# A change to a kernel

A Trainium2 kernel in raw Bass. Each change is traced through the code before it is run; then its result is given, and at the end why.

## The inputs

From the reference program:

~~~python
D_MODEL = 1024
BATCH = 1
SEQ = 256
DEPTH = 4
N_MIXERS = 3
N_A = (DEPTH + 2) // 3
N_B = (DEPTH + 1) // 3
N_C = DEPTH // 3
ATTN_GROUPS = ((128, 1), (512, 4), (2048, 16))
N_GROUPS = len(ATTN_GROUPS)
HEADS_PER_GROUP = 16
HEAD_DIM = 64
ROT_DIM = HEAD_DIM // 4
ROPE_THETA = 500000.0
QKV_WIDTH = 3 * N_GROUPS * HEADS_PER_GROUP * HEAD_DIM
ATTN_OUT_WIDTH = HEADS_PER_GROUP * HEAD_DIM
SC_WIDTH = 3
CONF_CONV_WIDTH = 31
FFN_DIM = 2816
FFN_CONV_WIDTH = 3
EPS_RMS = 1e-6
EPS_LN = 1e-5
NEG_INF = -1e30
DEPTH_2 = 1
N_META = 16
A_HEADS = 4
A_DK = 64
A_DV = 2 * A_DK
B_HEADS = 4
B_DQ = 128
B_DC = 256
B_DV = 128
IDX_HEADS = 8
IDX_DIM = 64
IDX_TOPK_MAX = 256
REL_BUCKETS = 32
REL_MAX_DIST = 128
N_BIAS_HEADS = A_HEADS + B_HEADS
D_FF = 2816
Q_BLOCK = 128
EPS = 1e-6
A_SCALE = A_DK ** -0.5
B_SCALE = B_DC ** -0.5
N_IN = sum(IN_SIZES)
IN_SPLITS = [int(v) for v in np.cumsum(IN_SIZES)[:-1]]
D_MIX = A_HEADS * A_DV + B_HEADS * B_DV
_drawn_inputs = setup_inputs
def setup_inputs(seed=0):
    out = dict(first_inputs(seed))
    for name, value in second_inputs(seed + 1).items():
        if name != "x":
            out[name + "_2"] = value
    return out
def setup_inputs(seed=0):
    import zlib
    import numpy as np
    out = dict(_drawn_inputs(seed))
    spreads = {}
    factors = {'cc_b_pw1': 7.819,
     'cc_b_dw': 3.794,
     'cc_ln_b': 7.971,
     'cc_b_pw2': 4.695,
     'rel_bias_2': 5.611,
     'ffn1_norm_2': 8.0,
     'mix_norm_2': 7.46,
     'a_q_norm_2': 8.0,
     'a_k_norm_2': 8.0,
     'a_lambda_q2_2': 26.448,
     'a_lambda_k2_2': 22.84,
     'a_subln_2': 200.0,
     'b_kv_norm_2': 8.0,
     'b_q_norm_2': 8.0,
     'ffn2_norm_2': 23.109,
     'a_lambda_q1_2': 8.0,
     'a_lambda_k1_2': 8.0}
    for name, (base, spread) in spreads.items():
        noise = np.random.default_rng([zlib.crc32(name.encode()), seed]).standard_normal(out[name].shape)
        drawn = base * np.exp(spread * noise) if base else spread * noise
        out[name] = __import__('jax').numpy.asarray(drawn.astype(out[name].dtype))
    for name, factor in factors.items():
        out[name] = (out[name] * factor).astype(out[name].dtype)
    return out
~~~

## The kernel

This version passes the check below. Parts that the changes do not touch are left out, as marked.

~~~python
import math
from contextlib import ExitStack
import numpy as np
import concourse.bass as bass
from concourse import mybir
F32 = mybir.dt.float32
F32R = mybir.dt.float32r
BF16 = mybir.dt.bfloat16
I32 = mybir.dt.int32
ALU = mybir.AluOpType
ACT = mybir.ActivationFunctionType
AX = mybir.AxisListType.X
P = 128
SEQ = 256
META = 16
TW = SEQ + META
D = 1024
KD = D // P
FF = 2816
KF = FF // P
# ... lines 21 to 28 left out
HEADS = 16
HD = 64
# ... lines 31 to 44 left out
C_MASK = C_CAUSAL + TW
C_END = C_MASK + 1024
def constants():
# ... lines 48 to 68 left out
    for par in range(2):
        at = C_MASK + par * 512
        same = 2 * p + par
        every = np.concatenate([2 * p, 2 * p + 1])
        for keys, window, dil in ((every, 128, 1), (same, 512, 4), (same, 2048, 16)):
# ... lines 74 to 80 left out
    def __init__(self, kind, n, kts, src, c0=META, w=SEQ, gain=0, bias=None, scale=1.0, layer=0, no=0):
        self.kind, self.n, self.kts, self.src = kind, n, kts, src
        self.spb = len(kts)
        self.c0, self.w = c0, w
        self.gain, self.bias, self.scale, self.layer, self.no = gain, bias, scale, layer, no
        self.s0, self.off, self.base, self.before, self.prev, self.nxt = 0, 0, {}, None, None, None
# ... lines 87 to 103 left out
    for name, rows in param_rows():
# ... lines 105 to 110 left out
def build(nc, A, out):
    col, at = {}, 0
    for name, rows in param_rows():
# ... lines 114 to 137 left out
        kind = l % 3
# ... lines 139 to 183 left out
    for ph in phases:
        ph.s0 = s
        ph.off = int(ph.ko and previous is None and count["post"] > 0)
        ph.base = dict(count)
        ph.before = previous
# ... lines 189 to 203 left out
        ph.follows = None
        if ph.kind in ("add", "postnorm"):
# ... lines 206 to 210 left out
        if ph.kind in ("ffn_in", "swiglu"):
# ... lines 212 to 217 left out
        if ph.kind in ("attention", "sc_b", "cc_mid"):
            count["hid"] += KD
        if ph.kind in ("sc_b", "cc_mid"):
            count["hh"] += KD
        if ph.kind in ("ffn_in", "cc_in", "swiglu", "sc_b"):
            count["sc"] += 4 * ph.n
    norm = None
    for ph, after in zip(phases, phases[1:]):
        ph.follows, after.prior, ph.next = after.kind, ph, after
    for ph in phases:
        norm = ph if ph.kind == "prenorm" else norm
        ph.norm = norm
# ... lines 230 to 233 left out
    for prev, ph in zip(streams, streams[1:]):
        prev.nxt, ph.prev = ph, prev
    final = Phase("end", 0, [], None)
    final.base, final.before = count, previous
    n_par_loads = par_loads()
    with ExitStack() as ctx:
# ... lines 240 to 252 left out
        def region(nbytes):
            at = where[0]
# ... lines 255 to 258 left out
        R_M = region(2 * KD * TILE)
        R_H = region(2 * KF * TILE)
        R_Q = region(48 * SEQ * 4)
# ... lines 262 to 273 left out
        qk = put("qk", [P, 48, SEQ], R_Q)
# ... lines 275 to 278 left out
        prob = put("prob", [P, 4, 512], R_M)
        probT = put("probT", [P, 2, 512], R_M + 8 * D)
# ... lines 281 to 313 left out
        par = sb("par", [P, n_par])
        gain0 = sb("gain0", [P, KD])
        ident = sb("ident", [P, P])
        identb = sb("identb", [P, P], BF16)
# ... lines 318 to 321 left out
        maskb = sb("maskb", [P, 1024], BF16)
# ... lines 323 to 328 left out
        nmax, rsum, rinv = cols1[:, 24:28], cols1[:, 28:32], cols1[:, 32:36]
# ... lines 330 to 348 left out
        ps = ctx.enter_context(nc.psum_tensor("ps", [P, 8, 512], F32))
# ... lines 350 to 378 left out
        tap_ready, silu_ready, hid_mul, hid_hi_ready, hid_ready = (
            sem("tap_ready"), sem("silu_ready"), sem("hid_mul"), sem("hid_hi_ready"), sem("hid_ready"))
        tab_ready, rope_in, rope_mid, rope_ready = sem("tab_ready"), sem("rope_in"), sem("rope_mid"), sem("rope_ready")
        scores_done, max_ready, exp_ready, rinv_ready, prob_ready = (
            sem("scores_done"), sem("max_ready"), sem("exp_ready"), sem("rinv_ready"), sem("prob_ready"))
        prob_turned = sem("prob_turned")
        probT_ready = [sem(f"probT_ready{x}") for x in range(2)]
        o_done, o_hi = sem("o_done"), sem("o_hi")
# ... lines 387 to 541 left out
        def rel_copies(act, ph):
            if ph in gaps:
                for k in rel_heads[gaps.index(ph)]:
                    act.wait_ge(rel_done, k + 1)
                    act.copy(skew_stage[:, k, 0:SKEW - 1], ps[:, k % 4, 0:SKEW - 1]).then_inc(skew_ready, 1)
# ... lines 547 to 558 left out
        def mix2_scalar(act, B):
# ... lines 560 to 567 left out
            act.activation(rq_std, ps[:, 6, 0:8], ACT.Sqrt, bias=eps_q).then_inc(rq_root, 1)
            load_table(act, ACT.Exp)
            for k, (k0, kn) in enumerate(KT):
                act.wait_ge(ct_done, k + 1)
                act.copy(c_tok[0:kn, k, :], ps[0:kn, (4, 5, 7)[k], 0:256]).then_inc(ct_copied, 1)
# ... lines 573 to 583 left out
            def high_b(n):
                q, head = unit(n)
                act.wait_ge(pr_done, n - 7)
                act.copy(hid_hi[:, 4 + head, q * P:(q + 1) * P], ps[:, 7, 0:P]).then_inc(ob_hi, 1)
# ... lines 588 to 593 left out
            for n in range(16):
# ... lines 595 to 598 left out
                act.copy(turned2[n % 2][:, 0:(2 + q) * P], ps[:, 4 + n % 2, 0:(2 + q) * P]).then_inc(t2_copied, 1)
# ... lines 600 to 603 left out
                if n >= 9:
                    act.wait_ge(o2_done, n)
                    act.copy(olT[(n - 1) % 2], ps[:, 6, 0:2 * P]).then_inc(ol_copied, 1)
# ... lines 607 to 616 left out
            act.copy(olT[1], ps[:, 6, 0:2 * P]).then_inc(ol_copied, 1)
            high_b(14)
            high_b(15)
        def mix2_vector(dve, B, link):
            def select(step):
                for q in range(2):
# ... lines 623 to 628 left out
                    if step == 0:
                        dve.tensor_tensor(acc, acc, causal[:, TW - w:TW], ALU.add).then_inc(sel_step, 1)
# ... lines 631 to 636 left out
            def row_max(n):
# ... lines 638 to 640 left out
                if n < 8:
                    dve.tensor_reduce(s2_negmax[b], ps[:, 2 * b:2 * b + 2, 0:w], AX, ALU.max, negate=True).then_inc(s2_max, 1)
# ... lines 643 to 646 left out
                dve.scalar_tensor_tensor(out=s, in0=ps[:, 2 * b, 0:w], scalar=rq[:, n - 8:n - 7], in1=bsel[:, n - 8, 0:w],
                                         op0=ALU.mult, op1=ALU.add).then_inc(s2_biased, 1)
                dve.wait_ge(s2_biased, n - 7)
                dve.tensor_reduce(s2_negmax[b][:, 0:1], s, AX, ALU.max, negate=True).then_inc(s2_max, 1)
# ... lines 651 to 686 left out
            for n in range(16):
# ... lines 688 to 693 left out
                else:
                    dve.wait_ge(ix_used, n)
                    dve.scalar_tensor_tensor(out=acc, in0=relu[n % 4][:, 0:w], scalar=wgt, in1=acc,
                                             op0=ALU.mult, op1=ALU.add).then_inc(ix_used, 1)
# ... lines 698 to 704 left out
            for n in range(16):
# ... lines 706 to 716 left out
                if n == 9:
                    dve.wait_ge(oa_sq, 8)
                    dve.tensor_scalar(oa_std, oa_sum, 1.0 / P, 1e-6 * OA_SCALE ** 2, ALU.mult, ALU.add).then_inc(oa_var, 1)
# ... lines 720 to 734 left out
        def mix2_tensor(pe, B):
            pe.wait_ge(drained_a, B["da"])
            pe.wait_ge(drained_b, B["db"])
            for n in range(16):
# ... lines 739 to 741 left out
                rows = slice((head % 2) * HD, (head % 2 + 1) * HD)
                pe.matmul(ps[:, n % 4, 0:KEYS[q]], z[rows, 12 + head // 2, META + q * P:META + (q + 1) * P],
                          z[rows, 18, 0:KEYS[q]], start=True, stop=True).then_inc(ix_done, 1)
# ... lines 745 to 759 left out
            def scores(n):
# ... lines 761 to 764 left out
                if n < 8:
                    for m in range(2):
                        pe.matmul(ps[:, 2 * b + m, 0:w], ident[:], rel2[:, head, TW - w:TW], start=True, stop=False,
                                  skip_group_check=True)
                    for m in range(2):
                        rows = slice(m * HD, (m + 1) * HD)
# ... lines 771 to 863 left out
        def _(sp):
# ... lines 865 to 880 left out
            for ph in phases:
                if not ph.n:
                    continue
                if ph.kind == "ckv":
                    sp.wait_ge(skew_stored[0], 16)
                    sp.wait_ge(skew_stored[1], 16)
                    sp.wait_ge(tile_done, ph.prior.base["t"])
# ... lines 888 to 892 left out
                if ph.prev is rel_phase:
                    sp.wait_ge(hid_ready, rel_phase.base["hid"])
# ... lines 895 to 906 left out
                if ph.kind == "out":
                    if ph.bias is not None:
                        sp.wait_ge(h_ready, 4 * ph.base["post"])
                        sp.dma_start(b_row[:], ph.bias.to_broadcast([P, D])).then_inc(bias_row_landed, 16)
# ... lines 911 to 915 left out
                    sp.wait_ge(hid_ready, ph.base["hid"])
# ... lines 917 to 939 left out
        def _(act):
# ... lines 941 to 945 left out
            act.copy(gain0[:], ps[:, 0, 0:KD]).then_inc(par_ready, 1)
# ... lines 947 to 950 left out
            def first_params():
                for j in range(2):
                    act.wait_ge(par_turned, j + 2)
                    w = min(512, n_par - 512 * j)
                    act.copy(par[:, 512 * j:512 * j + w], ps[:, 4 + j, 0:w]).then_inc(par_ready, 1)
                act.wait_ge(lam_done, 1)
                act.activation(lexp, ps[:, 6, 0:2], ACT.Exp).then_inc(lam_exp, 1)
            def first_casts():
                act.wait_ge(const_landed, 32)
                act.wait_ge(ident_landed, 32)
                act.copy(identb[:], ident[:]).then_inc(consts_cast, 1)
                act.copy(maskb[:], mask_f[:]).then_inc(consts_cast, 1)
            def split_hi(ph, i, j):
# ... lines 964 to 966 left out
                if ph.kind == "out" and j == 1:
                    act.copy(o[:, 0:2, :], src[:, 0:2, :]).then_inc(hi_half, 1)
                    o, src = o[:, 2:, :], src[:, 2:, :]
                act.copy(o, src).then_inc(hi_ready, 1)
            def first_slab_hi(out):
                act.wait_ge(raw2_landed, 16 * (out.base["post"] + 1))
                act.wait_ge(hid_ready, out.base["hid"])
                act.copy(w2_by[out.nxt.kind][0][:], raw2[:]).then_inc(hi2_ready, 1)
# ... lines 975 to 987 left out
            act.copy(first[0][:, 0:4, :], first[1][:, 0:4, :]).then_inc(hi_half, 1)
            act.wait_ge(par_ready, 1)
            for ph in phases:
                B = ph.base
                if ph.kind == "prenorm" and ph.before is None:
                    n, w = B["pre"], ph.w
                    if n:
                        rel_copies(act, ph.prior)
                    if n:
                        act.wait_ge(lo2_ready, B["post"])
                    for k in range(KD):
                        act.wait_ge(turned, KD * B["tok"] + k + 1)
                        g = par[:, ph.gain + k:ph.gain + k + 1] if n else gain0[:, k:k + 1]
                        o, src = a_hi[:, k, 0:w], turned_h(k, w)
                        if ph.follows == "qk":
                            o, src = halves(o), by_parity(src)
                        act.activation(o, src, ACT.Copy, scale=g).then_inc(ahi_ready, 1)
                        if w == TW:
                            act.copy(h[:, k, :], turned_h(k, w)).then_inc(hT_ready, 1)
                        if not n and k == 1:
                            act.wait_ge(raw_landed[0], 16)
                            act.copy(first[0][:, 4:, :], first[1][:, 4:, :]).then_inc(hi_ready, 1)
# ... lines 1010 to 1015 left out
                    act.activation(hstd[:, 0:2], hms, ACT.Sqrt, bias=eps_rms).then_inc(hstd_ready, 1)
                    if w == TW:
# ... lines 1018 to 1021 left out
                        act.activation(hstd[0:META, 2:3], hsum[0:META, 4:5], ACT.Sqrt, bias=eps_rms[0:META], scale=1.0 / D
# ... lines 1023 to 1029 left out
                    act.copy(rpre[:, 0:w], ps[:, 7, 0:w]).then_inc(row_ready, 1)
                    if not ph.dense.off:
                        first_casts()
                elif ph.kind == "prenorm":
                    n, c0, w = B["pre"], ph.c0, ph.w
                    for k in range(KD):
                        h_wait(act, ph, k)
                        g = par[:, ph.gain + k:ph.gain + k + 1]
                        act.activation(a_hi[:, k, 0:w], h[:, k, c0:c0 + w], ACT.Copy, scale=g).then_inc(ahi_ready, 1)
# ... lines 1039 to 1042 left out
                    act.activation(std[:, 0:w], ps[:, 7, 0:w], ACT.Sqrt, bias=eps_rms, scale=1.0 / D
# ... lines 1044 to 1046 left out
                elif ph.kind in ("qk", "z"):
# ... lines 1048 to 1051 left out
                elif ph.kind == "v":
                    act.wait_ge(rcol_done, ph.no + 1)
                    act.copy(rcol[:, 0:2], ps[:, 6, 0:64].rearrange("p (t c) -> p t c", c=32)[:, :, 0]
                             ).then_inc(rcol_ready, 1)
                    act.wait_ge(rcol_ready, ph.no + 1)
                    def body(i, is_last):
                        split_hi(ph, i, 1)
                        split_ahead(ph, i, is_last)
                        for t in range(2):
                            act.wait_ge(tile_done, i * 4 + (B["t"] + t + 3))
                            o = v_tok[t][:, bass.ds(i * 512, 512)]
                            act.activation(o, ps[:, 4 + t, :], ACT.Copy, scale=rcol[:, t:t + 1]
                                           ).then_inc((drained_a, drained_b)[t], 1)
                    bodies(act, ph.n, body)
                elif ph.kind == "attention":
                    u0, h0 = 2 * HEADS * ph.no, KD * ph.no
# ... lines 1068 to 1076 stand in the diff
                        act.copy(by_parity(hid_hi[:, k, 0:SEQ]), halves(ps[:, 6 + k % 2, 0:SEQ])).then_inc(o_hi, 1)
                    exp(0, 0)
                    exp(0, 1)
                    for n in range(HEADS):
                        if n + 1 < HEADS:
                            exp(n + 1, 0)
# ... lines 1083 to 1088 stand in the diff
                elif ph.kind == "out":
                    q0 = 4 * B["post"]
                    def square(n):
                        act.wait_ge(tile_done, B["t"] + n + 1)
                        act.activation(square_out[:, n // 2, :], out_chunk(n), ACT.Square, accum_out=osum[:, n:n + 1]
                                       ).then_inc(osq_ready, 1)
                    def bias_of_root(t, done):
                        act.wait_ge(osq_ready, q0 + done)
                        act.activation(obias[:, t:t + 1], osum[:, t:t + 1], ACT.Identity, scale=1.0 / D, bias=eps_rms
                                       ).then_inc(obias_ready, 1)
                    def root(t, done):
                        act.wait_ge(osq_ready, q0 + done)
                        act.wait_ge(obias_ready, 2 * B["post"] + t + 1)
                        act.activation(ostd[:, t:t + 1], osum[:, 2 + t:3 + t], ACT.Sqrt, bias=obias[:, t:t + 1],
                                       scale=1.0 / D).then_inc(post_std, 1)
                    for j in range(1, ph.spb):
                        if j > 1 or ph.prior.kind != "cc_mid":
# ... lines 1106 to 1119 left out
                elif ph.kind == "add":
# ... lines 1121 to 1126 left out
                elif ph.kind == "ffn_in":
                    taps = col["ffn_w_conv"] + ph.layer * 3 * 2 * KF
                    def first_tap(i, j):
# ... lines 1130 to 1134 left out
                        g = par[:, bass.ds(i * 2 + (taps + 2 * 2 * KF + (j % 2) + (j // 2) * KF), 1)]
                        act.activation(cv[:, j, :], ps[:, j, 0:SEQ], ACT.Copy, scale=g
# ... lines 1137 to 1149 left out
                elif ph.kind in ("swiglu", "cc_in"):
                    w = ph.w
                    def body(i, is_last):
                        split_second(ph, i)
                        for j in range(2):
# ... lines 1155 to 1159 left out
                            else:
                                act.activation(sg[:, j, 0:w], src, ACT.Sigmoid,
                                               bias=par[:, bass.ds(i * 2 + (col["cc_b_pw1"] + KD + j), 1)]
# ... lines 1163 to 1170 left out
                elif ph.kind == "sc_b":
                    def body(i, is_last):
                        split_hi(ph, i, 1)
                        for j in range(4):
# ... lines 1175 to 1178 left out
                            act.copy(hid_hi[:, i * 4 + j, 0:SEQ], work[:, i * 4 + j, 0:SEQ]).then_inc(hid_hi_ready, 1)
                    for i in range(ph.n):
                        body(i, i == ph.n - 1)
                elif ph.kind == "cc_mid":
                    def drain(t):
                        k, even = CC_PE[t], 4 + 2 * (t % 2)
                        act.wait_ge(cc_product, t + 1)
                        act.activation(cacc[:, k, :], ps[:, even, 0:SEQ], ACT.Identity,
                                       bias=par[:, col["cc_b_dw"] + k:col["cc_b_dw"] + k + 1])
                        act.copy(work[0:HD, k, 0:SEQ], ps[HD:P, even + 1, 0:SEQ])
                        act.copy(work[HD:P, k, 0:SEQ], ps[0:HD, even + 1, 0:SEQ]).then_inc(cc_drained, 1)
# ... lines 1190 to 1193 left out
                    for t in range(2):
                        act.wait_ge(cc_var, t + 1)
                        act.activation(cstat[:, 14 + t:15 + t], cstat[:, 2 * t + 1:2 * t + 2], ACT.Sqrt, bias=eps_ln
                                       ).then_inc(cc_std, 1)
                    load_table(act, ACT.Silu)
                    for k in range(KD):
                        act.wait_ge(cc_back, k + 1)
                        act.activation(work[:, k, 0:SEQ], ps[:, (0, 2, 1, 3)[k % 4], 0:SEQ], ACT.Silu,
                                       scale=par[:, col["cc_ln_g"] + k:col["cc_ln_g"] + k + 1],
                                       bias=par[:, col["cc_ln_b"] + k:col["cc_ln_b"] + k + 1]).then_inc(cc_silu, 1)
                        act.wait_ge(cc_silu, k + 1)
                        act.copy(hid_hi[:, k, 0:SEQ], work[:, k, 0:SEQ]).then_inc(hid_hi_ready, 1)
                elif ph.kind == "ckv":
# ... lines 1207 to 1209 left out
                    act.copy(rcol[0:META, 0:1], ps[0:META, 6, 0:1])
                    act.copy(rcol[:, 1:3], ps[:, 6, 32:96].rearrange("p (t c) -> p t c", c=32)[:, :, 0]
                             ).then_inc(rcol_ready, 1)
                    act.activation(rcol8[:, 1:3], ps[:, 6, 32:96].rearrange("p (t c) -> p t c", c=32)[:, :, 0], ACT.Copy,
                                   scale=8.0 ** -0.5).then_inc(rcol_ready, 1)
# ... lines 1215 to 1226 left out
                    for q in range(2):
                        last = act.activation(iwq[:, 8 * q:8 * q + 8], ps[:, 3, 8 * q:8 * q + 8], ACT.Copy,
                                              scale=rcol8[:, 1 + q:2 + q])
# ... lines 1230 to 1232 left out
                elif ph.kind == "va":
                    split_hi(ph, 0, 1)
                    for j in range(4):
# ... lines 1236 to 1239 left out
                        if j % 2 == 0:
                            act.activation(va[:, 1, c:c + SW], ps[:, j, 0:SW], ACT.Copy, scale=rcol[:, 1:2]
                                           ).then_inc(drained_a if j < 2 else drained_b, 1)
                        else:
                            act.activation(va[:, 2, c:c + SW], ps[:, j, 0:SW], ACT.Copy, scale=rcol[:, 2:3])
                            act.activation(va[0:META, 0, c:c + SW], ps[0:META, j, SW:2 * SW], ACT.Copy,
                                           scale=rcol[0:META, 0:1]).then_inc(drained_a if j < 2 else drained_b, 1)
                        gn_squares(act, 5 + j)
                        gn_root(act, 4 + j)
                        for n in (2 * j, 2 * j + 1):
                            act.wait_ge(ql_done, n + 1)
                            act.copy(qlat[:, n, :], ps[:, 6 + n % 2, 0:SEQ]).then_inc(ql_copied, 1)
# ... lines 1252 to 1254 left out
            for t in range(4):
                act.wait_ge(out_done, t + 1)
                act.copy(y_out[:, t // 2, (t % 2) * 512:(t % 2 + 1) * 512], ps[:, t, :]).then_inc(out_copied, 1)
        @block.vector
        def _(dve):
# ... lines 1260 to 1264 left out
            dve.memset(identb[:], 1.0)
            dve.memset(maskb[:, 0:512], 1.0).then_inc(start_set, 1)
# ... lines 1267 to 1277 left out
            def first_angles():
# ... lines 1279 to 1281 left out
                link(dve.tensor_scalar(trig[0][:], trig[1][:], 1.0 / TWO_PI, ROUND, ALU.mult, ALU.add))
                link(dve.tensor_scalar(trig[0][:], trig[0][:], ROUND, None, ALU.subtract))
            def first_rests():
                for part in (PI_A, PI_B, PI_C):
                    link(dve.scalar_tensor_tensor(out=trig[1][:], in0=trig[0][:], scalar=-part, in1=trig[1][:],
                                                  op0=ALU.mult, op1=ALU.add))
# ... lines 1288 to 1381 left out
            def residual(post, n):
                dve.wait_ge(out_gained, 4 * post + n + 1)
                dve.scalar_tensor_tensor(out=h_chunk(n), in0=gained[n % 3][:], scalar=orstd[:, n % 2:n % 2 + 1],
                                         in1=h_chunk(n), op0=ALU.mult, op1=ALU.add).then_inc(h_ready, 1)
            def residual_first(post):
                dve.wait_ge(out_gained, 4 * post + 2)
                for at, end in ((0, P), (P, 512)):
                    op = dve.scalar_tensor_tensor(out=h_chunk(1)[:, at:end], in0=gained[1][:, at:end], scalar=orstd[:, 1:2],
                                                  in1=h_chunk(1)[:, at:end], op0=ALU.mult, op1=ALU.add)
                    op.then_inc(h_ready if at else h_first, 1)
            for ph in phases:
                B = ph.base
                if ph.kind == "prenorm":
                    n, w = B["pre"], ph.w
                    def moments(c):
                        at = 12 * (c % 2) + 6 * (c // 2)
                        dve.bn_stats(hstat[:, at:at + 6], h_chunk(c)).then_inc(hst_ready, 1)
# ... lines 1399 to 1401 left out
                    def mean_square_end(t):
                        dve.wait_ge(hag_ready, 2 * B["tok"] + 2)
                        mean = hstat[:, 24 + 2 * t:25 + 2 * t]
                        dve.scalar_tensor_tensor(out=hms[:, t:t + 1], in0=mean, scalar=mean, in1=hstat[:, 25 + 2 * t:26 + 2 * t],
                                                 op0=ALU.mult, op1=ALU.add).then_inc(hms_ready, 1)
# ... lines 1407 to 1503 left out
                elif ph.kind == "qk":
# ... lines 1505 to 1535 left out
                elif ph.kind == "out":
                    if ph is rel_phase:
                        dve.wait_ge(hid_ready, B["hid"])
# ... lines 1539 to 1542 left out
                    for j in range(1, ph.spb):
                        if j > 1 or ph.prior.kind != "cc_mid":
# ... lines 1545 to 1551 left out
                elif ph.kind == "add":
# ... lines 1553 to 1555 left out
                    def add(i, j):
                        dve.wait_ge(tile_done, i * 4 + (B["t"] + j + 1))
                        o = h[:, bass.ds(i * 4 + j, 1), ph.c0:ph.c0 + w].rearrange("p a t -> p (a t)")
                        dve.scalar_tensor_tensor(out=o, in0=ps[:, 4 + j, 0:w], scalar=ph.scale, in1=o, op0=ALU.mult,
                                                 op1=ALU.add).then_inc(drained_a if j < 2 else drained_b, 1)
                    def body(i, is_last):
# ... lines 1562 to 1565 left out
                        add(i, 0)
                        add(i, 1)
                        if ph.spb == 6:
                            split_lo(ph, i, 4)
                            split_lo(ph, i, 5)
                        split_ahead(ph, i, is_last)
                        add(i, 2)
                        add(i, 3)
                    bodies(dve, ph.n, body)
                elif ph.kind == "attention":
                    u0, h0 = 2 * HEADS * ph.no, KD * ph.no
# ... lines 1577 to 1583 stand in the diff
                        dve.reciprocal(rinv[:, at:at + 1], rsum[:, at:at + 1]).then_inc(rinv_ready, 1)
                        dve.wait_ge(rinv_ready, u)
                        dve.tensor_scalar(prob[:, at, :], prob[:, at, :], rinv[:, at:at + 1], None, ALU.mult
                                          ).then_inc(prob_ready, 1)
                    def low(k):
                        dve.wait_ge(o_hi, h0 + k + 1)
                        dve.tensor_tensor(by_parity(hid_lo[:, k, 0:SEQ]), halves(ps[:, 6 + k % 2, 0:SEQ]),
                                          by_parity(hid_hi[:, k, 0:SEQ]).bitcast(F32), ALU.subtract).then_inc(hid_ready, 1)
                    for x in range(2):
                        row_max(0, x)
                    for x in range(2):
                        normalise(0, x)
                    for n in range(HEADS):
# ... lines 1597 to 1606 stand in the diff
                elif ph.kind == "ffn_in":
                    taps = col["ffn_w_conv"] + ph.layer * 3 * 2 * KF
                    def tap(i, j, back):
                        g = par[:, bass.ds(i * 2 + (taps + (2 - back) * 2 * KF + (j % 2) + (j // 2) * KF), 1)]
                        return dve.scalar_tensor_tensor(out=cv[:, j, back:SEQ], in0=ps[:, j, 0:SEQ - back],
                                                        scalar=g, in1=cv[:, j, back:SEQ], op0=ALU.mult, op1=ALU.add)
                    def conv(i, js):
                        for j in js:
                            dve.wait_ge(tap_ready, i * 4 + (B["tap"] + j + 1))
                            tap(i, j, 1).then_inc(tap_mid, 1)
# ... lines 1617 to 1629 left out
                elif ph.kind in ("swiglu", "cc_in"):
# ... lines 1631 to 1636 left out
                    def body(i, is_last):
# ... lines 1638 to 1647 left out
                        for j in range(2):
                            dve.wait_ge(tile_done, i * 4 + (B["t"] + 3 + j))
                            dve.wait_ge(scaled, i * 4 + (B["sc"] + 3 + j))
                            if ph.kind == "swiglu":
                                dve.wait_ge(hid_ready, i * 2 + (B["hid"] + j - 1))
                                dve.tensor_tensor(hs[:, j, 0:w], ps[:, 2 + j, 0:w], sg[:, j, 0:w], ALU.mult
                                                  ).then_inc(drained_b, 1)
                            else:
                                o = gpad[:, bass.ds(i * 2 + j, 1), PAD:PAD + SEQ].rearrange("p a t -> p (a t)")
                                dve.scalar_tensor_tensor(
                                    out=o, in0=ps[:, 2 + j, 0:w],
                                    scalar=par[:, bass.ds(i * 2 + (col["cc_b_pw1"] + j), 1)],
                                    in1=sg[:, j, 0:w], op0=ALU.add, op1=ALU.mult).then_inc(drained_b, 1)
                    bodies(dve, ph.n, body, ko=True)
                elif ph.kind == "sc_ch":
# ... lines 1663 to 1665 left out
                    def body(i, is_last):
# ... lines 1667 to 1678 left out
                        for back in range(3):
                            for j in range(2):
                                dve.wait_ge(drained_b, i * 2 + (B["db"] + j + 1))
                                g = par[:, bass.ds(i * 2 + (w0 + (2 - back) * KD + j), 1)]
# ... lines 1683 to 1686 left out
                                else:
                                    dve.wait_ge(sc_tap, i * 6 + (2 * back - 1 + j))
                                    dve.scalar_tensor_tensor(out=o, in0=src, scalar=g, in1=o, op0=ALU.mult,
                                                             op1=ALU.add).then_inc(sc_tap, 1)
# ... lines 1691 to 1702 left out
                elif ph.kind == "cc_mid":
                    w0, b0 = col["cc_w_dw"], col["cc_b_dw"]
                    for k in CC_DVE:
                        g = w0 + (TAPS - 1) * KD + k
                        dve.tensor_scalar(cacc[:, k, :], gpad[:, k, PAD:PAD + SEQ], par[:, g:g + 1],
                                          par[:, b0 + k:b0 + k + 1], ALU.mult, ALU.add).then_inc(cc_tap, 1)
                    with dve.Fori(0, TAPS - 1) as j:
                        for c, k in enumerate(CC_DVE):
                            dve.wait_ge(cc_tap, j * len(CC_DVE) + (c + 1))
                            dve.scalar_tensor_tensor(out=cacc[:, k, :], in0=gpad[:, k, bass.ds(j, SEQ)],
                                                     scalar=par[:, bass.ds(j * KD + (w0 + k), 1)], in1=cacc[:, k, :],
                                                     op0=ALU.mult, op1=ALU.add).then_inc(cc_tap, 1)
                    split_lo(ph.next, 0, 1)
                    for t, k in enumerate(CC_PE):
                        dve.wait_ge(cc_drained, t + 1)
                        dve.tensor_tensor(cacc[:, k, :], cacc[:, k, :], work[:, k, 0:SEQ], ALU.add).then_inc(cc_added, 1)
                    def moments(t, half):
                        at = 16 + 12 * t + 6 * half
                        return dve.bn_stats(cstat[:, at:at + 6], ps[:, 2 * t + half, :])
# ... lines 1722 to 1740 left out
                    for k in range(KD):
                        dve.wait_ge(hid_hi_ready, B["hh"] + k + 1)
                        dve.tensor_tensor(hid_lo[:, k, 0:SEQ], work[:, k, 0:SEQ], hid_hi[:, k, 0:SEQ].bitcast(F32),
                                          ALU.subtract).then_inc(hid_ready, 1)
# ... lines 1745 to 1747 left out
        def _(pool):
            load_params(pool, 1, par_landed_pool)
            for ph in phases:
                B = ph.base
                if ph.kind in ("ffn_in", "swiglu"):
                    w = ph.w
                    def body(i, is_last):
                        for j in range(2):
# ... lines 1756 to 1767 left out
                            pool.tensor_tensor(lo, hs[:, j, 0:w], hi.bitcast(F32), ALU.subtract).then_inc(hid_ready, 1)
                    bodies(pool, ph.n, body)
                elif ph.kind == "cc_in":
# ... lines 1771 to 1775 left out
                    for t in range(len(CC_PE)):
                        taps = par[:, w0:w0 + TAPS * KD].rearrange("p (j k) -> p j k", k=KD)[:, :, CC_PE[t]:CC_PE[t] + 1]
# ... lines 1778 to 1783 left out
                elif ph.kind == "sc_b":
                    for k in range(KD):
                        pool.wait_ge(hid_hi_ready, B["hh"] + k + 1)
                        pool.tensor_tensor(hid_lo[:, k, 0:SEQ], work[:, k, 0:SEQ], hid_hi[:, k, 0:SEQ].bitcast(F32),
                                           ALU.subtract).then_inc(hid_ready, 1)
                elif ph.kind == "qk":
                    with pool.Fori(0, ph.n) as i:
                        for j in range(4):
                            pool.wait_ge(rope_mid, i * 4 + (4 * ph.n * ph.no + j + 1))
                            o = qk[:, bass.ds(i * 4 + j, 1), :].rearrange("p a t -> p (a t)")
                            pool.tensor_tensor(o, rope_cos[:, j, :], rope_sin[:, j, :], ALU.add).then_inc(rope_ready, 1)
# ... lines 1795 to 1798 left out
                elif ph.kind == "mix2":
                    pool.wait_ge(drained_b, B["db"])
                    pool.wait_ge(gn_out, 10)
                    for k in range(2):
                        pool.tensor_scalar(ckey[:, k, :], z[:, 16 + k, :], par[:, gl + k:gl + k + 1], None, ALU.mult
# ... lines 1804 to 1812 left out
        def _(pe):
# ... lines 1814 to 1847 left out
            for ph in phases:
# ... lines 1849 to 1851 left out
                elif ph.ko:
# ... lines 1853 to 1858 left out
                    def turn_tokens(k, t):
                        at = w - SEQ + t * P
                        return pe.transpose(ps[:, 4 + k % 4, at:at + P], h_tok[:, t, k * P:(k + 1) * P], ident[:])
# ... lines 1862 to 1872 left out
                    def keep_on(count):
                        if n and pre.prior not in gaps:
                            for _ in range(count):
                                pe.matmul(ps[:, 3, :], identb[:], maskb[:, 0:512], start=True, stop=True)
                    if tok:
# ... lines 1878 to 1896 left out
                        if n and pre.prior in gaps:
                            pe.wait_ge(skew_ready, rel_heads[gaps.index(pre.prior)][-1] + 1)
# ... lines 1899 to 1937 left out
                    def spread_row():
# ... lines 1939 to 1942 left out
                        for t in range(2):
                            at = w - SEQ + t * P
                            o, src = ps[:, 7, at:at + P], spread[:, t, :]
                            if ph.kind == "qk":
# ... lines 1947 to 1975 left out
                    if ph.kind == "qk":
# ... lines 1977 to 2010 left out
                elif ph.kind == "out":
                    kf = sum(ph.kts[0::2])
                    pe.wait_ge(row_ready, B["tok"])
                    for j in range(ph.spb):
                        if j == 1:
                            pe.wait_ge(lo_half, B["post"] + 2)
                        else:
                            slab_split(ph, 0, j)
                        k0 = sum(ph.kts[j % 2:j:2])
                        wh, wl = wide_view(w_hi[ph.slot(j)], ph.kts[j]), wide_view(w_lo[ph.slot(j)], ph.kts[j])
                        for t in range(2):
                            n, c = 2 * (j % 2) + t, slice(t * P, (t + 1) * P)
                            for k in range(ph.kts[j]):
                                if j == 1 and t == 0 and k == 2:
# ... lines 2025 to 2030 stand in the diff
                                    pe.wait_ge(cc_silu, k + 1)
                                    turn_back(k + 4)
                            if j >= ph.spb - 2:
                                mm.then_inc(tile_done, 1)
                        if j < ph.spb - 2:
                            mm.then_inc(mid_used, 1)
                elif ph.kind == "add":
                    if ph.spb == 2:
                        pe.wait_ge(oa_lo, 8)
                        pe.wait_ge(ob_lo, 8)
                    w = ph.w
                    kf = KD if ph.spb == 2 else KF
                    with pe.Fori(0, ph.n) as i:
                        for pair in range(2):
                            k0 = 0
                            for part in range(ph.spb // 2):
                                s = ph.spb // 2 * pair + part
                                slab_split(ph, i, s)
                                for t in range(2):
# ... lines 2050 to 2053 left out
                                    for k in range(ph.kts[s]):
                                        if j == 0 and ph.spb == 6:
                                            pe.wait_ge(hid_ready, B["hid"] - kf + k0 + k + 1)
                                        mm = mm3(ps[:, 4 + j, 0:w], w_hi[ph.slot(s)][:, k, c], w_lo[ph.slot(s)][:, k, c],
                                                 hid_hi[:, k0 + k, 0:w], hid_lo[:, k0 + k, 0:w], k0 + k == 0,
                                                 k0 + k == kf - 1)
                                    if k0 + ph.kts[s] == kf:
                                        mm.then_inc(tile_done, 1)
                                if k0 + ph.kts[s] < kf:
# ... lines 2063 to 2102 left out
                                pe.wait_ge(ql_copied, n - 1)
                            else:
                                pe.wait_ge(u_landed, 32)
                            pe.matmul(ps[:, 6 + n % 2, 0:SEQ], uk[:, n // 2, (n % 2) * P:(n % 2 + 1) * P],
                                      z[:, 8 + n // 2, META:TW], start=True, stop=True).then_inc(ql_done, 1)
                    gn_sums(pe, 8)
                elif ph.kind == "attention":
                    u0, n0, h0 = 2 * HEADS * ph.no, HEADS * ph.no, KD * ph.no
                    def scores(n):
# ... lines 2112 to 2126 stand in the diff
                    def turn(n):
                        for x in range(2):
                            pe.wait_ge(prob_ready, u0 + 2 * n + x + 1)
                            if n:
                                pe.wait_ge(probT_ready[x], n0 + n)
                            for c in range(4):
                                mm = pe.transpose(ps[:, 4 + x, c * P:(c + 1) * P], prob[:, 2 * (n % 2) + x, c * P:(c + 1) * P],
                                                  ident[:])
                            mm.then_inc(prob_turned, 1)
                    def values(n):
                        k, par = n // 2, n % 2
                        for x in range(2):
                            pe.wait_ge(probT_ready[x], n0 + n + 1)
                        if par == 0 and k >= 2:
                            pe.wait_ge(hid_ready, B["hid"] + k - 1)
                        for c, (g, t) in enumerate(((0, 0), (0, 1), (1, par), (2, par))):
                            for x in range(2):
                                v = v_tok[t][:, g * D + (2 * k + x) * HD:g * D + (2 * k + x + 1) * HD]
                                mm = pe.matmul(ps[x * HD:(x + 1) * HD, 6 + k % 2, par * P:(par + 1) * P], v,
                                               probT[:, x, c * P:(c + 1) * P], start=(c == 0), stop=(c == 3))
                        if par == 1:
# ... lines 2148 to 2153 left out
                    for n in range(HEADS):
                        if n + 1 < HEADS:
# ... lines 2156 to 2159 left out
                    values(HEADS - 1)
                elif ph.kind == "cc_mid":
                    for t, k in enumerate(CC_PE):
                        even = 4 + 2 * (t % 2)
                        pe.wait_ge(drained_b, ph.prior.base["db"] + k + 1)
# ... lines 2165 to 2167 left out
                        for j in range(TAPS):
                            for r in range(2):
                                rows, c = slice(r * HD, (r + 1) * HD), r if j % 2 == 0 else 1 - r
                                mm = pe.matmul(ps[c * HD:(c + 1) * HD, even + j % 2, 0:SEQ], diag[rows, t, j, :],
                                               gpad[rows, k, j:j + SEQ], start=(j < 2), stop=(j >= TAPS - 2))
# ... lines 2173 to 2193 left out
                    for _ in range(5):
                        pe.matmul(ps[:, 4, :], identb[:], maskb[:, 0:512], start=True, stop=True)
# ... lines 2196 to 2231 left out
~~~

## The check

Each version is built for the chip and then run in the instruction-level simulator with its race detector on. The run must end, and the outputs must be finite and agree with the reference within bounds. A version can fail by a data race, a semaphore race, a deadlock, NaN or inf, wrong values, a read of memory that it has not written, or a refusal by the build. The simulator fills memory that was never written with NaN and refuses most reads of bytes that still belong to an earlier tile. The race detector takes semaphore waits and drains, with what follows from them, as order. Queue order serves between TensorE's matmuls and transposes, except in the row-tile case below; on another engine it does not order a compute instruction's write after an earlier compute instruction's read, whatever the distance. It also counts as data races, when nothing orders them, two engines on one PSUM bank and 32-partition quadrant, reads included; two matmuls from different row tiles of one tiling mode into one bank and quadrant; and two Pool instructions in which different Q7 cores both read or both write the same 16 partitions, the cores being counted from each operand's start partition. A wait on an engine's compute instruction covers its earlier compute instructions. Most reads of SBUF or PSUM bytes last written under another tensor's name are refused, padding included.

## Change 1, to the kernel above

~~~diff
--- before.py
+++ after.py
@@ -1068,9 +1068,7 @@
                     def exp(n, x):
                         at = 2 * (n % 2) + x
                         act.wait_ge(max_ready, u0 + 2 * n + x + 1)
-                        if n >= 2:
-                            act.wait_ge(prob_turned, u0 + 2 * (n - 2) + x + 1)
-                        act.activation(prob[:, at, :], ps[:, at, :], ACT.Exp, bias=nmax[:, at:at + 1],
+                        act.activation(prob[:, at, :], prob[:, at, :], ACT.Exp, scale=-1.0, bias=nmax[:, at:at + 1],
                                        accum_out=rsum[:, at:at + 1]).then_inc(exp_ready, 1)
                     def high(k):
                         act.wait_ge(o_done, h0 + k + 1)
@@ -1083,6 +1081,9 @@
                             exp(n + 1, 1)
                         act.wait_ge(prob_turned, u0 + 2 * n + 1)
                         act.copy(probT[:, 0, :], ps[:, 4, :]).then_inc(probT_ready[0], 1)
+                        if n % 2:
+                            act.wait_ge(prob_turned, u0 + 2 * n + 2)
+                            act.copy(probT[:, 1, :], ps[:, 5, :]).then_inc(probT_ready[1], 1)
                         if n % 2 == 0 and n:
                             high(n // 2 - 1)
                     high(KD - 1)
@@ -1577,7 +1578,10 @@
                     def row_max(n, x):
                         at = 2 * (n % 2) + x
                         dve.wait_ge(scores_done, u0 + 2 * n + x + 1)
-                        dve.tensor_reduce(nmax[:, at:at + 1], ps[:, at, :], AX, ALU.max, negate=True).then_inc(max_ready, 1)
+                        if n >= 2:
+                            dve.wait_ge(prob_turned, u0 + 2 * (n - 2) + x + 1)
+                        dve.tensor_tensor_reduce(prob[:, at, :], ps[:, at, :], maskb[:, (n % 2) * 512:(n % 2 + 1) * 512], -1.0,
+                                                 3.0e38, ALU.add, ALU.min, nmax[:, at:at + 1]).then_inc(max_ready, 1)
                     def normalise(n, x):
                         at, u = 2 * (n % 2) + x, u0 + 2 * n + x + 1
                         dve.wait_ge(exp_ready, u)
@@ -1597,10 +1601,12 @@
                         if n + 1 < HEADS:
                             for x in range(2):
                                 row_max(n + 1, x)
-                            for x in range(2):
-                                normalise(n + 1, x)
-                        dve.wait_ge(prob_turned, u0 + 2 * n + 2)
-                        dve.tensor_copy(probT[:, 1, :], ps[:, 5, :]).then_inc(probT_ready[1], 1)
+                            normalise(n + 1, 0)
+                        if n % 2 == 0:
+                            dve.wait_ge(prob_turned, u0 + 2 * n + 2)
+                            dve.tensor_copy(probT[:, 1, :], ps[:, 5, :]).then_inc(probT_ready[1], 1)
+                        if n + 1 < HEADS:
+                            normalise(n + 1, 1)
                         if n % 2 == 0 and n:
                             low(n // 2 - 1)
                     low(KD - 1)
@@ -2025,6 +2031,8 @@
                                     slab_split(ph, 0, 1)
                                 if j % 2 == 0 and t == 0:
                                     pe.wait_ge(hid_ready, B["hid"] - kf + k0 + k + 1)
+                                if ph.prior.kind == "attention" and j == 0 and t == 1 and k == 0:
+                                    pe.wait_ge(hid_ready, B["hid"] - kf + KD - 1)
                                 mm = mm3(out_chunk(n), hid_hi[:, k0 + k, c], hid_lo[:, k0 + k, c], wh[:, k, :], wl[:, k, :],
                                          k0 + k == 0 and ph.bias is None, k0 + k == kf - 1)
                                 if ph.prior.kind == "cc_mid" and j == 0 and t == 0:
@@ -2112,15 +2120,12 @@
                         k, par = n // 2, n % 2
                         own = slice(par * P, (par + 1) * P)
                         if n >= 2:
-                            pe.wait_ge(exp_ready, u0 + 2 * (n - 1))
-                        for x in range(2):
-                            pe.matmul(ps[:, 2 * par + x, :], identb[:], maskb[:, par * 512:(par + 1) * 512], start=True,
-                                      stop=False, skip_group_check=True)
+                            pe.wait_ge(max_ready, u0 + 2 * (n - 1))
                         for g, c in enumerate((slice(0, 256), slice(256, 384), slice(384, 512))):
                             for x in range(2):
                                 rows = slice(x * HD, (x + 1) * HD)
                                 keys = qk[rows, 24 + 8 * g + k, :] if g == 0 else qk[rows, 24 + 8 * g + k, own]
-                                mm = pe.matmul(ps[:, 2 * par + x, c], qk[rows, 8 * g + k, own], keys, start=False, stop=(g == 2),
+                                mm = pe.matmul(ps[:, 2 * par + x, c], qk[rows, 8 * g + k, own], keys, start=True, stop=True,
                                                skip_group_check=True)
                                 if g == 2:
                                     mm.then_inc(scores_done, 1)
~~~

### Trace

1. The hunks, in order.
   - ACT `exp(n, x)`: drops the `prob_turned` wait; reads `prob[:, at, :]` instead of PSUM bank `at`, with `scale=-1.0`.
   - ACT loop: for odd n it also copies bank 5 to `probT[:, 1, :]` and increments `probT_ready[1]`.
   - DVE `row_max`: takes the `prob_turned` wait for n>=2; `tensor_tensor_reduce` reads bank `at` and `maskb`, writes `prob` and `nmax`, increments `max_ready`.
   - DVE loop: the bank 5 copy runs only for even n and stands between `normalise(n+1, 0)` and `normalise(n+1, 1)`.
   - PE `out`: new wait on `hid_ready` at j=0, t=1, k=0 after attention.
   - PE `scores`: mask matmuls gone, the wait moves from `exp_ready` to `max_ready`, and each score matmul has `start=True, stop=True`.

2. Arithmetic. Formerly a bank held mask + score and `nmax` was the negated maximum. Read as (in0 add in1) times -1.0, reduced with min from 3.0e38, the new instruction leaves `prob` = -(score + mask) and `nmax` = -max(score + mask). `exp` then forms exp(-1.0 * prob + nmax) = exp(score + mask - max), as before. A mask near -1e30 becomes about +1e30, which is finite and below 3.0e38, so it does not disturb the minimum. The argument order and scale semantics of the call are not printed. The values fit that reading and no other sensible one.

3. Operand legality. in0 is fp32 PSUM [128, 512]. in1 is bf16 SBUF [128, 512], with columns 0:512 or 512:1024 of the 1024. Only one tensor input is in PSUM, and the Trainium skill's PSUM page allows exactly one. The output is SBUF, and all operands start at partition 0, so no quadrant mismatch arises.

4. Score banks. For n=0 the three slices 0:256, 256:384 and 384:512 cover bank 0 (x=0) and bank 1 (x=1). Could a later `start=True` destroy an earlier slice? The PSUM page says that it clears written bits, not data, and no slice accumulates, so all 512 columns survive. Row tiles 0:64 and 64:128 go to different banks, 2*par and 2*par+1. Removing the full-height mask matmuls therefore brings no two row tiles onto one bank.

5. Bank reuse. `scores(2)` waits `max_ready >= u0+2`, meaning `row_max(0,0)` and `row_max(0,1)` are complete. Those are now the only readers of banks 0 and 1, since `exp` reads SBUF. At n=15 the wait is u0+28, covering row_max(13, 1), the last reader of banks 2 and 3. This closes.

6. Who wrote `maskb` before the DVE read? ACT casts it in `first_casts`, during the first prenorm. The DVE waits only on `scores_done`. The ACT v drains follow the casts and increment `drained_a`/`drained_b`. PE needs those drains for bank reuse in the v loop, which precedes `scores`. The exact waits are among left-out lines, but PE itself used to read `maskb` in `scores`, and the diff removes no wait on the cast. So `scores_done` carries the order to the DVE.

7. `prob` slots. For (n=2, x=0), at=0, `row_max` waits `prob_turned >= u0+1`, which is `turn(0)` for x=0, the last reader of slot 0. For (15,1), at=3, the wait is u0+28, the turn of (13,1). `exp(n,x)` waits `max_ready` for the same unit, so its in-place write comes after the DVE write and, through it, after the old transpose. For n=0 and 1 no turn precedes, but `prob` overlays `R_M`. Earlier PE reads there precede the scores on PE, and `scores_done` covers them; the DVE and ACT producers of those operands had been awaited by PE. The other `R_M` tenants are left out.

8. Small columns. `nmax[at]` is rewritten by `row_max(n)` after `prob_turned` of n-2, which follows `prob_ready` and `exp_ready` of n-2, so `exp(n-2)` has read it. `rsum[at]` is rewritten by `exp(n)`, which follows `row_max(n)` and so the reciprocal of n-2. `rinv[at]` closes by the same chain. The wait dropped from ACT is recovered transitively.

9. Is `probT_ready[1]` a semaphore race, now that DVE and ACT both increment it? n=0: DVE gives n0+1. `turn(1)` waits for n0+1, then `prob_turned` reaches u0+4, and ACT gives n0+2. `turn(2)` waits for n0+2 before DVE can give n0+3. The increments are strictly chained, so each threshold has one possible setter. The same chain orders the two engines on bank 5 and the writes of `probT[:, 1, :]`.

10. `probT[:, 1, :]` against `values(n-1)`. The PE loop lines are partly left out. The ACT copy for x=0 already writes single-buffered `probT[:, 0, :]` behind only `prob_turned` of n, which needs `values(n-1)` ahead of `turn(n)`. ACT for x=1 waits for the later increment u0+2n+2, so the same reads are covered.

11. Deadlock, trip n=0: DVE does row_max(1,0), row_max(1,1), normalise(1,0), then waits `prob_turned >= u0+2`. `turn(0)` needs prob_ready u0+2, from before the loop. It does not need normalise(1,1). ACT exp(1,*) needs only the row_maxes. Trip n=1: DVE row_max(2) needs turn(0) and scores(2), both reachable; ACT exp(2,*) follows; ACT then waits for turn(1), whose prob_ready u0+4 came from normalise(1,1) at trip 0. Trip n=2: DVE waits `prob_turned` u0+6; turn(2) needs normalise(2,1) from trip 1 and the ACT copy of trip 1. That copy waits on nothing from DVE trip 2. Middle trip n=8 has `low(3)` waiting `high(3)`, which waits `o_done` from values(7), before turn(8). Trip 15: ACT does both copies, DVE none, and values(15) runs. No cycle.

12. What did the DVE copy at n=15 also carry? It followed `low(6)`, the read of bank 6, so `values(15)` used to cover that read. With ACT copying at n=15 this cover is gone. The new wait is `B["hid"] - kf + KD - 1` = B - 8 + 7 = B-1, exactly `low(6)` done. It stands before the first matmul of out_chunk(1). The bank map of `out_chunk` is left out; if chunk 0 used bank 6 the wait would be late, while at t=0 the k waits begin only at B-7. The wait's position matches chunk 1 in that bank. Bank 7 keeps its former order, since `low(7)` was never covered by that copy. `high(6)` is covered by `low(6)` through `o_hi`.

13. The added `hid_ready` wait cannot hang: `low(6)` and `low(7)` depend on values(13) and values(15), earlier on PE.

14. Weighing. The waits that left with removed lines are all recovered by chains. The riskiest access is the DVE write of `prob` in `row_max`, closed by `dve.wait_ge(prob_turned, u0 + 2 * (n - 2) + x + 1)`. Next come the lost `low(6)` cover, closed by the new wait unless the unseen bank map disagrees, and the unprinted signature. No fault follows from the printed lines, so a pass is forecast.

Verdict before the run: it passes the check (chance of passing: 83 in 100).

### Result

The version passed the check. It also gave the right result on a Trainium2 chip.

## Why change 1 passed

A near version failed with a data race:

~~~text
PsumBankConflict: PSUM bank conflict (core 0): PE WRITE(ps) and the earlier DVE READ(ps) both use PSUM bank 6, partitions 0-31, and nothing orders them: the earlier instruction is DVE instruction #430 and engine PE is only synchronized with DVE instructions through #429.
Prior Instruction I-3850 : DVE TensorTensor wait:S[o_hi]>=7 out=[dt.float32r@hid_lo_65_set+1632:[[5984, 128], [1, 2], [2, 128]]] in=[dt.float32@ps_set+3072:[[4096, 128], [1, 256]], dt.float32@hid_hi_64_set+1632:[[5984, 128], [1, 2], [2, 128]]] op=AluOpType.subtract  update:S[hid_ready]++1
[cut]
~~~

From that version to this one:

~~~diff
--- before.py
+++ after.py
@@ -2032,4 +2032,6 @@
                                 if j % 2 == 0 and t == 0:
                                     pe.wait_ge(hid_ready, B["hid"] - kf + k0 + k + 1)
+                                if ph.prior.kind == "attention" and j == 0 and t == 1 and k == 0:
+                                    pe.wait_ge(hid_ready, B["hid"] - kf + KD - 1)
                                 mm = mm3(out_chunk(n), hid_hi[:, k0 + k, c], hid_lo[:, k0 + k, c], wh[:, k, :], wl[:, k, :],
                                          k0 + k == 0 and ph.bias is None, k0 + k == kf - 1)
~~~

The weak place is PSUM bank 6 at the hand-over from attention to `out`. At n=14 DVE runs `normalise(15, 1)`, then `low(6)`, which reads `ps[:, 6 + k % 2, 0:SEQ]`. Before the change, DVE's n=15 bank 5 copy stood after `low(6)`, and `values(15)` waits for its `probT_ready[1]`, so PE was ordered behind that read. Now ACT makes that copy. The last attention wait on `hid_ready`, in `values(14)`, is attention base + 6, which reaches only `low(5)`.

The line that restores the order is `pe.wait_ge(hid_ready, B["hid"] - kf + KD - 1)`. With kf = 8 it is B - 1, the increment of `low(6)`.

The near version lacks only this wait. Its message names a DVE subtract with `S[o_hi]>=7` at `ps_set+3072`; 3072 / 512 = 6, so this is `low(6)` on bank 6. PE is synchronized only through #429, likely the final `tensor_scalar` of `normalise(15, 1)`, which `turn(15)` awaits. The PE write is likely the first matmul of `out_chunk(1)`; its bank map is left out.

The rule comes from the check and the PSUM page: two engines on one bank and quadrant need an order. This version also ran correctly on a chip.

The trace in hindsight. Step 12 decided it: it saw the cover lost with DVE's n=15 copy and recounted the new wait as B-1. Step 14 put the `prob` write first among the risks and this cover second; the near run shows a failure for the cover.

Steps 6, 7, 10, 11 and 12 rested on left-out lines: the cast order, the other `R_M` tenants, the order of `values(n-1)` and `turn(n)`, and the `out_chunk` map. Step 2 inferred the argument order of `tensor_tensor_reduce`. The pass settles that meaning, the late-wait doubt on bank 6, and, for the simulator's race detector, the `maskb`, `R_M` and `probT` orders.

To carry over. When a copy moves from one engine to another, list the earlier reads on the old engine that its semaphore increment also covered, and check that the next phase's first write to each such PSUM bank still waits for them.
